# A change to a kernel

A Trainium2 kernel in Tile. Each change is traced through the code before it is run; then its result is given, and at the end why.

## The inputs

From the reference program:

~~~python
D_MODEL = 1024
BATCH = 1
SEQ = 1024
DEPTH = 1
CTX_LEN = 256
GRID_W = 64
D_MIX = 1024
HEAD_DIM = 64
N_Q_HEADS = 8
N_KV_HEADS = 2
Q_PER_KV = N_Q_HEADS // N_KV_HEADS
D_ATTN = N_Q_HEADS * HEAD_DIM
D_KV = N_KV_HEADS * HEAD_DIM
N_GM_GROUPS = 8
GM_GROUP_DIM = 64
D_GM = N_GM_GROUPS * GM_GROUP_DIM
CHUNK = 128
Q_BLOCK = 128
D_IN = D_ATTN + 2 * D_KV + 2 * D_GM
ROPE_THETA = 10000.0
N_EXPERTS = 16
CAPACITY_FACTOR = 2
EXPERT_FF = 2048
EPS = 1e-6
kernel_name = "hybrid_gqa_gmlp_ecmoe_dit_layer"
_drawn_inputs = setup_inputs
def setup_inputs(seed: int = 0) -> dict:
    key = jax.random.key(seed)
    ks = jax.random.split(key, 21)
    f32 = jnp.float32
    L = DEPTH
    def nrm(k, shape, s):
        return jax.random.normal(k, shape, f32) * s
    return {
        "x": nrm(ks[0], (BATCH, SEQ, D_MODEL), 1.0),
        "c": nrm(ks[1], (BATCH, D_MODEL), 1.0),
        "ctx": nrm(ks[2], (BATCH, CTX_LEN, D_MODEL), 1.0),
        "c_ctx": nrm(ks[3], (D_MODEL,), 1.0),
        "w_mod": nrm(ks[4], (L, D_MODEL, 6 * D_MODEL), D_MODEL ** -0.5),
        "b_mod": nrm(ks[5], (L, 6 * D_MODEL), 0.02),
        "g_mix": 1.0 + nrm(ks[6], (L, D_MODEL), 0.02),
        "g_ffn": 1.0 + nrm(ks[7], (L, D_MODEL), 0.02),
        "w_in": nrm(ks[8], (L, D_MODEL, D_IN), D_MODEL ** -0.5),
        "q_gain": 1.0 + nrm(ks[9], (L, HEAD_DIM), 0.02),
        "k_gain": 1.0 + nrm(ks[10], (L, HEAD_DIM), 0.02),
        "v_gain": 1.0 + nrm(ks[11], (L, D_GM), 0.02),
        "w_s": nrm(ks[12], (L, N_GM_GROUPS, CHUNK, CHUNK), CHUNK ** -0.5),
        "b_s": 1.0 + nrm(ks[13], (L, N_GM_GROUPS, CHUNK), 0.02),
        "w_out": nrm(ks[14], (L, D_MIX, D_MODEL), D_MIX ** -0.5),
        "w_router": nrm(ks[15], (L, D_MODEL, N_EXPERTS), D_MODEL ** -0.5),
        "w1": nrm(ks[16], (L, N_EXPERTS, D_MODEL, EXPERT_FF), D_MODEL ** -0.5),
        "w3": nrm(ks[17], (L, N_EXPERTS, D_MODEL, EXPERT_FF), D_MODEL ** -0.5),
        "w2": nrm(ks[18], (L, N_EXPERTS, EXPERT_FF, D_MODEL), EXPERT_FF ** -0.5),
        "g_final": 1.0 + nrm(ks[19], (D_MODEL,), 0.02),
    }
def setup_inputs(seed=0):
    import zlib
    import numpy as np
    out = dict(_drawn_inputs(seed))
    spreads = {}
    factors = {'ctx': 4.481,
     'g_mix': 2.947,
     'g_ffn': 2.778,
     'q_gain': 8.0,
     'k_gain': 8.0,
     'v_gain': 4.111,
     'b_s': 3.405,
     'g_final': 2.832}
    for name, (base, spread) in spreads.items():
        noise = np.random.default_rng([zlib.crc32(name.encode()), seed]).standard_normal(out[name].shape)
        drawn = base * np.exp(spread * noise) if base else spread * noise
        out[name] = __import__('jax').numpy.asarray(drawn.astype(out[name].dtype))
    for name, factor in factors.items():
        out[name] = (out[name] * factor).astype(out[name].dtype)
    return out
~~~

## The kernel

This version passes the check below. Parts that the changes do not touch are left out, as marked.

~~~python
from contextlib import ExitStack
from itertools import chain
import concourse.bass as bass
import concourse.tile as tile
from concourse import mybir
from concourse._compat import with_exitstack
F32 = mybir.dt.float32
F32R = mybir.dt.float32r
BF = mybir.dt.bfloat16
I32 = mybir.dt.int32
AF = mybir.ActivationFunctionType
OP = mybir.AluOpType
AX = mybir.AxisListType
PSUM = bass.MemoryType.PSUM
P = 128
D = 1024
S = 1024
CTX = 256
NT = S // P
NC = CTX // P
NK = NT + NC
DJ = D // P
HD = 64
NQ = 8
NKV = 2
QPK = NQ // NKV
NE = 16
CAP = 128
FF = 2048
EPS = 1e-6
BIG = 4096.0
def rows(ap, r0, nr, c0, nc_):
    w = ap.shape[-1]
    return bass.AP(tensor=ap.tensor, offset=ap.offset + r0 * w + c0,
                   ap=[[w, P], [P * w, nr // P], [1, nc_]])
def bcast(ap, n):
    return bass.AP(tensor=ap.tensor, offset=ap.offset, ap=[[0, P], [1, n]])
@with_exitstack
def layer(ctx: ExitStack, tc: tile.TileContext, a, out, dbg=None):
    nc = tc.nc
    dbg = dbg or {}
    def pool(name, bufs=1, side=None, **kw):
        return tc.alloc_tile_pool(name=name, bufs=bufs, side=side, reuse_waits="tile", **kw)
    acc = tc.dram_tile([S, D], F32, name="acc")
    xn2d = tc.dram_tile([S, D], F32, name="xn2d")
    consts = pool("consts")
    rawp = pool("rawp", 2, side="right")
    whl = pool("whl", 6, side="right")
    def w_pair():
        return [[whl.tile([P, 2, 512], F32R, name=n) for n in ("whi", "wlo")] for _ in range(2)]
    def w_part(pair, jj):
        return [w[:, jj % 2, :] for w in pair[jj // 2]]
    ident = consts.tile([P, P], F32, name="ident")
# ... lines 54 to 56 left out
    sel4 = consts.tile([4, 2], F32, name="sel4")
    nc.vector.tensor_add(sel4, ident[:4, 0:2], ident[:4, 2:4])
    mhalf = consts.tile([P, 20], F32, name="mhalf")
    nc.vector.memset(mhalf, -0.5)
    junk = consts.tile([P, 1], F32, name="junk")
    onec = consts.tile([P, 1], F32, name="onec")
    nc.vector.memset(onec, 1.0)
    def rsqrt_mean(dst, ss, n, w):
        nc.vector.tensor_scalar(dst, ss, 1.0 / n, EPS, op0=OP.mult, op1=OP.add)
        nc.gpsimd.tensor_tensor(dst, dst, mhalf[:, :w], op=OP.pow)
    NV = 32 + 48 + 8
    colv = consts.tile([P, NV], F32, name="colv")
    csil = consts.tile([P, DJ, 2], F32, name="csil")
    c4 = consts.tile([P, DJ, 4], F32R, name="c4")
    modc = consts.tile([P, 16, 2], F32, name="modc")
    modl = consts.tile([P, 32], F32, name="modl")
    B1, B2 = modc[:, 0:8, :], modl[:, 8:16]
    G1 = consts.tile([P, DJ, 2], F32, name="G1")
    G2 = consts.tile([P, DJ], F32, name="G2")
    wr = consts.tile([P, DJ, NE], F32, name="wr")
    brow = consts.tile([P, NE], F32, name="brow")
    affs = consts.tile([P, NT, NE], F32, name="affs")
    gate = consts.tile([P, NE], F32, name="gate")
    idx = consts.tile([P, NE], I32, name="idx")
    mixp = pool("mixp")
    HA = [mixp.tile([P, 2, DJ, P], F32R, name=f"H{i}") for i in range(2)]
    gms = pool("gms")
    def gm_tile(dt):
        return gms.tile([P, 4096], dt, name="gm")
    kvp = pool("kvp")
    K1 = kvp.tile([P, NKV, NK * P], F32R, name="K1")
    V = kvp.tile([P, NK * NKV, HD], F32, name="V")
    cosG, sinG = (kvp.tile([P, NT, 2, 32], F32, name=n) for n in ("cosG", "sinG"))
    QD = [kvp.tile([P, NQ, 2, HD], F32, name="qd")]
    pa = pool("pa", 1)
    HL = [kvp.tile([P, 4, DJ, P], F32R, name="HL0")]
    def h1_tiles(dt):
        return [kvp.tile([P, 4, DJ, P], dt, name=n) for n in ("HL1", "HH1")]
    def h_part(w, t):
        return (HA[t // 2][:, t % 2] if t < 4 else HH1[:, t - 4]) if w == 0 else HL[t // 4][:, t % 4]
# ... lines 97 to 100 left out
    vecs = xs.tile([NV, P], F32, name="vecs")
    nc.scalar.activation(csil[:, 0, 0:1], onec, AF.Silu)
    for r0, n, src in ((0, 8, "c"), (8, 8, "c_ctx")):
        nc.sync.dma_start(vecs[r0:r0 + n], a[src].rearrange("(r p) -> r p", p=P))
    pv = psA.tile([P, 512], F32, name="tp", bufs=3)
# ... lines 106 to 108 left out
    nc.vector.tensor_sub(c4[:, :, 2:4], csil, c4[:, :, 0:2].bitcast(F32))
    def split_to(hi, lo, src, eng=None):
        nc.scalar.copy(hi, src)
        (eng or nc.vector).tensor_tensor(lo, src, hi.bitcast(F32), op=OP.subtract)
    XS = {}
    gm4 = gm_tile(F32)
    def x_load(kt):
        XS[kt] = gm4[:, (kt - 4) * D:(kt - 3) * D] if 4 <= kt < 8 else xs.tile(
            [P, D], F32, name="x", bufs=4)
        nc.sync.dma_start(XS[kt], a["x"][kt * P:(kt + 1) * P, :] if kt < NT else
                          a["ctx"][(kt - NT) * P:(kt - NT + 1) * P, :])
    def x_prep(kt):
        x = XS[kt]
        jk = xs.tile([P, D], BF, name="jk")
        r = xs.tile([P, 1], F32, name="r", bufs=3)
        nc.scalar.activation(jk, x, AF.Square, accum_out=r)
        rsqrt_mean(r, r, D, 1)
        yield
        nc.vector.tensor_scalar(x, x, r, None, op0=OP.mult)
        yield
    def x_steps(kts):
        gs = [x_prep(kt) for kt in kts]
        next(gs[0])
        for g, g2 in zip(gs, gs[1:] + [iter(())]):
            next(g2, None)
            yield
            next(g)
            yield
    def modulate(g, n, j):
        i = 1 if g == 2 else 0
        pt = psA.tile([P, 512], F32, name="tp", bufs=3)[:, :n * P]
        for t in range(n):
            nc.tensor.transpose(pt[:, t * P:(t + 1) * P], XS[g * 4 + t][:, j * P:(j + 1) * P], ident)
        h = xs.tile([P, 512], F32, name="h", bufs=2)[:, :n * P]
        pv, hv = (w.rearrange("p (t c) -> p t c", t=n) for w in (pt, h))
        parts = [(slice(0, 2), HA[0]), (slice(2, 4), HA[1])] if g == 0 else [(slice(0, n), HH1 if g == 1 else HHC)]
        for t, hi in parts:
            nc.scalar.activation(hi[:, :, j, :], pv[:, t], AF.Identity, scale=G1[:, j, i:i + 1], bias=B1[:, j, i:i + 1])
        nc.vector.tensor_scalar(h, pt, G1[:, j, i:i + 1], B1[:, j, i:i + 1], op0=OP.mult, op1=OP.add)
        for t, hi in parts:
            nc.vector.tensor_sub(HL[g][:, t, j, :], hv[:, t], hi[:, :, j, :].bitcast(F32))
    def kv_group(g, side, steps):
        n = 2 if g == 2 else 4
        ps = [psA.tile([P, 512], F32, name="pj", bufs=4) for _ in range(n)]
# ... lines 153 to 169 left out
    pm1 = psA.tile([P, 512], F32, name="pk", bufs=1)[:, :32].rearrange("p (b i) -> p b i", i=2)
    wraw = [rawp.tile([P, 4, 512], F32, name="raw") for _ in range(2)]
# ... lines 172 to 174 left out
    wraw += [rawp.tile([P, 4, 512], F32, name="raw") for _ in range(2)]
    CB = (2, 3, 0, 1)
    def mod_load(n):
        nc.sync.dma_start(wraw[n], rows(a["w_mod"], n % 2 * 512, 512, CB[n // 2] * 512, 512))
    def mod_rows(n):
        jh = n % 2
        if jh == 0:
            XS["pr"] = psA.tile([P, 512], F32, name="pj", bufs=4)
        pr = XS["pr"]
        pair = w_pair()
        for h in range(2):
            split_to(*pair[h], wraw[n][:, h * 2:h * 2 + 2, :])
        for jj in range(4):
# ... lines 188 to 191 left out
    def mod_columns(n, pr):
        mr = xs.tile([P, 512], F32, name="h", bufs=2)[:4]
        nc.vector.tensor_copy(mr, pr[:4, :])
        for b in range(4):
            nc.tensor.matmul(pm1[:, CB[n] * 4 + b, :], mr[:, b * P:(b + 1) * P], sel4, start=True, stop=True)
    for n in range(2):
        mod_load(n)
    for r0, nr, src in ((16, 8, "g_mix"), (24, 8, "g_ffn"), (32, 48, "b_mod"), (80, 8, "b_s")):
# ... lines 200 to 207 left out
    pr = None
    for n in range(8):
        mod_rows(n)
        if n == 2:
            pv = psA.tile([P, 512], F32, name="tp", bufs=3)
# ... lines 213 to 217 left out
        pr = XS["pr"]
# ... lines 219 to 240 left out
    wraw = [rawp.tile([P, 4, 512], F32, name="raw") for _ in range(2)]
    wb = [w_pair() for _ in range(2)]
    for jh in range(2):
        nc.sync.dma_start(wraw[jh], rows(a["w_in"], jh * 512, 512, c0, 512))
    def w_steps():
        for jh in range(2):
            for jj in range(4):
                split_to(*w_part(wb[jh], jj), wraw[jh][:, jj, :], nc.gpsimd)
                yield
    wkv = [[w.rearrange("p a b -> p (a b)").rearrange("p (j c) -> p j c", j=4) for w in h] for h in wkv]
    cosT, sinT = (pa.tile([P, NT, 32], F32, name=n) for n in ("cosT", "sinT"))
    qgb = pa.tile([P, 2, 32], F32, name="qgb")
    kgb = pa.tile([P, HD], F32, name="kgb")
    vgb = pa.tile([P, 512], F32, name="vgb")
    wsT = pa.tile([P, 8, P], F32, name="wsT")
    kraw = pa.tile([P, NK, NKV, HD], F32, name="kraw")
# ... lines 257 to 264 left out
    HHC = gmc[:, 0]
# ... lines 266 to 273 left out
    wsr = pq_.tile([P, 8, P], F32, name="kr")
    nc.sync.dma_start(wsr, a["w_s"].rearrange("g i j -> i g j"))
    NS = 3 * NT
    C0 = (768 + 512, 768, 0)
    plan = {}
    def at(s, k, f, *args):
        plan.setdefault((s, k), []).append((f, args))
    wst = [wb, [None, None], [None, None]]
    wrest = rawp.tile([P, 4, 512], F32, name="raw")
    def w_load(n, jh, jj):
        r0 = jh * 512 + jj * P
        nc.sync.dma_start(wrest[:, jj, :], a["w_in"][r0:r0 + P, C0[n]:C0[n] + 512])
    def w_split(n, jh, jj):
        if jj == 0:
            wst[n][jh] = w_pair()
        split_to(*w_part(wst[n][jh], jj), wrest[:, jj, :], nc.vector if jh and jj % 2 == 0 else nc.gpsimd)
    for n in (1, 2):
        s0 = (n - 1) * NT
        for jj in range(4):
# ... lines 293 to 296 left out
    wg = rawp.tile([P, 4, 512], F32, name="raw")
    gs = {}
    def g_load(n):
        if n < 64:
            cb, j = divmod(n, DJ)
            nc.sync.dma_start(wg[:, n % 4, :], a["w_mod"][j * P:(j + 1) * P, 2048 + cb * 512:2560 + cb * 512])
    def g_unit(n):
        cb, j = divmod(n, DJ)
        if n < 64:
            if j == 0:
                gs[cb] = pq_.tile([P, 512], F32, name="g", bufs=2)
# ... lines 308 to 312 left out
        if j == 2 and cb:
            gs["pm"] = psA.tile([P, 512], F32, name="pk", bufs=1)
# ... lines 315 to 330 left out
    def k_norm(step):
        kv = kraw.rearrange("p t g d -> p (t g) d")
        if step == 0:
            ks["big"] = pq_.tile([P, NK, NKV, HD], F32, name="big")
            ks["ss"] = pq_.tile([P, NK * NKV], F32, name="kss")
# ... lines 336 to 344 left out
        if step == 4:
            ks["kr"] = pq_.tile([P, NT, NKV * 2, 32], F32, name="kr")
# ... lines 347 to 359 left out
    def k_pair(t2, step):
        if step == 0:
            kd = ks["kd"] = pq_.tile([P, 2, NKV, 2, HD], F32, name="vp")
# ... lines 363 to 366 left out
        if step == 1:
            pk = psA.tile([P, 512], F32, name="tp", bufs=3)
# ... lines 369 to 383 left out
    def ws_transposed():
        for h in range(2):
            pw = psA.tile([P, 512], F32, name="tp", bufs=3)
            for g in range(4):
                nc.tensor.transpose(pw[:, g * P:(g + 1) * P], wsr[:, h * 4 + g, :], ident)
            nc.scalar.copy(wsT[:, h * 4:h * 4 + 4, :], pw.rearrange("p (g i) -> p g i", g=4))
    at(0, 7, ws_transposed)
    ps = {}
    vst = {}
    def v_norm(t):
        vg = vst[t] = pq_.tile([P, 512], F32, name="vv", bufs=2)
        nc.scalar.activation(vg, ps[t], AF.Gelu)
        sq = pq_.tile([P, 512], BF, name="jk")
        r = vst["r", t] = pq_.tile([P, 1], F32, name="r", bufs=2)
        nc.scalar.activation(sq, vg, AF.Square, accum_out=r)
        rsqrt_mean(r, r, 512, 1)
    def v_gain(t):
        if t % 2 == 0:
            vst["vp"] = pq_.tile([P, 8, 2, 64], F32, name="vp")
        nc.vector.scalar_tensor_tensor(vst["vp"][:, :, t % 2, :], vst[t].rearrange("p (g d) -> p g d", g=8),
                                       vst["r", t], vgb.rearrange("p (g d) -> p g d", g=8), op0=OP.mult, op1=OP.mult)
    def v_mix(t, hf):
        pm = vst["pm", hf] = psA.tile([P, 512], F32, name="tp", bufs=3).rearrange("p (g s d) -> p g s d", g=4, s=2)
        for gg in range(4):
            nc.tensor.matmul(pm[:, gg], wsT[:, hf * 4 + gg, :], vst["vp"][:, hf * 4 + gg], start=True, stop=True)
    def v_bias(t, hf):
        for s_ in range(2):
            nc.vector.tensor_tensor(
                gmall[t + s_].rearrange("p (g d) -> p g d", g=8)[:, hf * 4:hf * 4 + 4, :], vst["pm", hf][:, :, s_, :],
                bsc[:, hf * 4:hf * 4 + 4].unsqueeze(2).to_broadcast([P, 4, 64]), op=OP.add)
# ... lines 414 to 422 left out
    def u_gate(s):
        u = pq_.tile([P, 512], F32, name="vv", bufs=2)
        nc.scalar.activation(u, ps[s], AF.Gelu)
        nc.gpsimd.tensor_tensor(gmall[s - NT], gmall[s - NT], u, op=OP.mult)
# ... lines 427 to 429 left out
    def q_tables():
        g = qgb[:, None].to_broadcast([P, NT, 2, 32])
        nc.gpsimd.tensor_tensor(cosG, cosT.unsqueeze(2).to_broadcast([P, NT, 2, 32]), g, op=OP.mult)
        nc.gpsimd.tensor_tensor(sinG, sinT.unsqueeze(2).to_broadcast([P, NT, 2, 32]), g, op=OP.mult)
    at(14, 7, q_tables)
    qst = {}
    def q_norm(t):
        if t == 0:
            qst["tmp"] = pq_.tile([P, NK, NKV, HD], F32, name="big").rearrange("p t g d -> p (t g d)")
        sq = qst["tmp"][:, :512]
        nc.scalar.activation(sq, ps[2 * NT + t], AF.Square)
        ss = qst["ss", t] = kvp.tile([P, NQ], F32, name="ss", bufs=2)
        nc.vector.tensor_reduce(out=ss, in_=sq.rearrange("p (h d) -> p h d", h=NQ), axis=AX.X, op=OP.add)
        rsqrt_mean(ss, ss, HD, NQ)
    def q_gain(t):
        if t < NT - 1:
            qn = pq_.tile([P, NQ, HD], F32, name="vv", bufs=2)
        else:
            qn = pb_.tile([P, 512], F32, name="pf", bufs=4).rearrange("p (h d) -> p h d", h=NQ)
# ... lines 449 to 457 left out
    def q_rotate(t):
        qn = qst[t]
        xv = qn.rearrange("p h (s i) -> p h s i", s=2)
        if t % 4 == 0:
            w = mixp.tile([P, 2048], F32, name=f"H{t // 4}")
            qall.extend(w[:, i * 512:(i + 1) * 512] for i in range(4))
        dv = qall[t].rearrange("p (h s i) -> p h s i", h=NQ, s=2)
        ts = qst["tmp"][:, 512:1024] if t < NT - 1 else pb_.tile([P, 512], F32, name="pf", bufs=4)
# ... lines 466 to 478 left out
    def small_loads():
        nc.sync.dma_start(qgb.rearrange("p s i -> p (s i)"), bcast(a["q_gain"], HD))
        nc.sync.dma_start(wr, a["w_router"].rearrange("(j p) e -> p j e", p=P))
# ... lines 482 to 484 left out
    QAB = [[hflat[0][:, 2560:3072], hflat[0][:, 3072:3584]], [hflat[0][:, 3584:], hflat[1][:, 3584:]]]
    VH, VL = (hflat[i][:, :(1 + 2 * NK * NKV) * HD] for i in (1, 2))
    def k_second(g):
        nc.scalar.copy(K2[:HD, g], K1[:HD, g])
    def k_ones():
        nc.gpsimd.memset(K2[HD:].bitcast(F32), 1.0 / HD)
    def exp_table():
        nc.scalar.activation(junk, onec, AF.Exp)
    def v_ones():
        for w, val in ((VH, 1.0), (VL, 0.0)):
            w = w.rearrange("p (b d) -> p b d", d=HD)
            nc.gpsimd.memset(w[:, ::2, :].bitcast(F32), val)
    def v_split():
        hi, lo = (w.rearrange("p (b d) -> p b d", d=HD)[:, 1::2, :] for w in (VH, VL))
        split_to(hi, lo, V)
# ... lines 500 to 505 left out
    HORD = (0, 2, 1, 3)
    U = {}
    def head(u, psum, tags):
        ptile = lambda k: psum.tile([P, 512], F32, name=tags[k][0], bufs=tags[k][1])
# ... lines 510 to 520 left out
        QA, QB = QAB[0][u % 2], QAB[1][u % 2]
# ... lines 522 to 524 left out
        mx = kvp.tile([P, QPK, 3], F32, name="mx", bufs=2)
# ... lines 526 to 542 left out
        m4 = kvp.tile([P, QPK], F32, name="m4", bufs=2)
# ... lines 544 to 552 left out
    def head0(n):
        for _ in range(n):
            next(h0, None)
# ... lines 556 to 558 left out
    for s in range(NS):
        n, t = divmod(s, NT)
        p = ps[s] = psA.tile([P, 512], F32, name="pj", bufs=4)
# ... lines 562 to 570 left out
        for f, args in plan[sk]:
# ... lines 572 to 579 left out
    psA.release()
    def dump(name, tl):
        if name in dbg:
            nc.gpsimd.dma_start(dbg[name], tl)
    psB = pool("psB", 1, space=PSUM)
    gtp = pool("gtp", side="right")
    gt1b = pb_.tile([P, D], F32, name="gt1b")
    gt2b = gtp.tile([P, D], F32, name="gt2b")
    def gates():
        nc.vector.scalar_tensor_tensor(G2, modl[:, 16:24], 1.0, gffnc, op0=OP.add, op1=OP.mult)
        pr = psB.tile([P, 512], F32, name="tp", bufs=2)
# ... lines 591 to 594 left out
        nc.vector.tensor_tensor(wr, wr, G2.unsqueeze(2).to_broadcast([P, DJ, NE]), op=OP.mult)
        yield
        for c0, dst in ((0, gt1b), (24, gt2b)):
            for hf in range(2):
                pb = psB.tile([P, 512], F32, name="tp", bufs=2)
# ... lines 600 to 604 left out
    def scores(u, kt):
        QA, QB = U[u]
        g = u % NKV
        pst = psB.tile([P, 512], F32, name="st", bufs=2)
        nc.tensor.matmul(pst, K1[:, g, kt * P:(kt + 1) * P], QA, start=True, stop=False)
        nc.tensor.matmul(pst, K2[:, g, kt * P:(kt + 1) * P], QB, start=False, stop=True)
        pf = pb_.tile([P, 512], F32, name="pf", bufs=4)
        nc.scalar.activation(pf, pst, AF.Exp, scale=HD ** -0.5)
        ph = pb_.tile([P, 512], F32R, name="ph", bufs=LAG + 1)
# ... lines 614 to 617 left out
        pl = pb_.tile([P, 512], F32R, name="pl", bufs=LAG + 1)
        (nc.vector if kt in PL_DVE else nc.gpsimd).tensor_tensor(pl, pf, ph.bitcast(F32), op=OP.subtract)
        return ph, pl
    def values(u, k, ph, pl):
        t, g = divmod(u, NKV)
        if k == 0:
            U["po", u] = psB.tile([P, 512], F32, name="po", bufs=2)
# ... lines 625 to 631 left out
        if k == NK - 1:
            del U["po", u], U[u]
            rec = pb_.tile([P, 256], F32, name="rec", bufs=1)
# ... lines 635 to 641 left out
    def w_out(cb, jh, later=None):
        raw = rawp.tile([P, 4, 512], F32, name="raw")
# ... lines 644 to 646 left out
        for jj in range(4):
# ... lines 648 to 656 left out
    NU = NT * NKV
    LAG = 4
    PL_DVE = (2, 6)
# ... lines 660 to 687 left out
    rt = pool("rt", side="right")
    psC = pool("psC", 1, space=PSUM)
    pc_ = pool("pc", 1)
    w4 = [raw4.tile([P, 4, 512], F32R, name="raw") for _ in range(2)]
    wob[1][1] = [[w[:, h * 2:h * 2 + 2, :] for w in w4] for h in range(2)]
    for jj in range(4):
        split_to(*w_part(wob[1][1], jj), wlast[0][:, jj, :])
    upper = pc_.tile([P, P], BF, name="upper")
# ... lines 696 to 698 left out
    ones_bf = pc_.tile([P, P], BF, name="ones_bf")
    nc.vector.memset(ones_bf, 1.0)
    slots = rt.tile([P, CAP], F32, name="slots")
    nc.gpsimd.iota(slots, pattern=[[1, CAP]], base=-int(BIG), channel_multiplier=0,
                   allow_small_or_imprecise_dtypes=True)
    info = rt.tile([P, NT, NE, 5], BF, name="info")
    pos = rt.tile([P, NT, NE], F32, name="pos")
    for t in range(NT):
        nc.vector.memset(info[:, t, :, 0:1], float(t))
    pio = pc_.tile([P, 1], F32, name="pio")
    nc.gpsimd.iota(pio, pattern=[[0, 1]], base=0, channel_multiplier=1, allow_small_or_imprecise_dtypes=True)
    nc.vector.tensor_copy(info[:, :, :, 1], pio[:, :, None].to_broadcast([P, NT, NE]))
    def cleaners(x, n):
        d = n // 2
        while d:
            y = pc_.tile([NE, CAP], F32, name="bit", bufs=4)
            xv, yv = (v.rearrange("e (b s d) -> e b s d", s=2, d=d) for v in (x, y))
            nc.vector.tensor_tensor(yv[:, :, 0, :], xv[:, :, 0, :], xv[:, :, 1, :], op=OP.max)
            nc.vector.tensor_tensor(yv[:, :, 1, :], xv[:, :, 0, :], xv[:, :, 1, :], op=OP.min)
            x = y
            d //= 2
            yield
        return x
    TOP = {}
    def sort_chunk(t, src):
        h = CAP // 2
        l = pc_.tile([NE, CAP], F32, name="l", bufs=2)
# ... lines 726 to 734 left out
        x = pc_.tile([NE, CAP], F32, name="bit", bufs=4)
# ... lines 736 to 739 left out
        if 0 < t < NT - 1:
            y = pc_.tile([NE, CAP], F32, name="bit", bufs=4)
# ... lines 742 to 744 left out
        if t < NT - 1:
            y = pc_.tile([NE, CAP], F32, name="top", bufs=2)
# ... lines 747 to 750 left out
    def c_load(t):
        xr = pc_.tile([P, D], F32, name="xr", bufs=3)
        nc.sync.dma_start(xr, a["x"][t * P:(t + 1) * P, :])
        mh = pc_.tile([P, DJ, P], F32R, name="mh", bufs=2)
        ml = pc_.tile([P, DJ, P], F32R, name="ml", bufs=2)
        split_to(mh[:, :4, :], ml[:, :4, :], qall[t].rearrange("p (j t) -> p j t", j=4), nc.gpsimd)
        pt = psC.tile([P, 512], F32, name="tp", bufs=2)
        for jj in range(4):
            nc.tensor.transpose(pt[:, jj * P:(jj + 1) * P], gmall[t][:, jj * P:(jj + 1) * P], ident)
        split_to(mh[:, 4:, :], ml[:, 4:, :], pt.rearrange("p (j t) -> p j t", j=4))
        return xr, mh, ml
    def c_proj(ps, mh, ml, cb, js):
        for j in js:
            hi, lo = w_part(wob[cb][j // 4], j % 4)
            nc.tensor.matmul(ps, mh[:, j, :], hi, start=(j == 0), stop=False)
            nc.tensor.matmul(ps, mh[:, j, :], lo, start=False, stop=False)
            nc.tensor.matmul(ps, ml[:, j, :], hi, start=False, stop=(j == DJ - 1))
    def c_half(t, cb, ps, xr, sq):
        sl = slice(cb * 512, (cb + 1) * 512)
        nc.vector.tensor_add(xr[:, sl], ps, xr[:, sl])
        jk = pc_.tile([P, 512], BF, name="jk", bufs=1)
# ... lines 772 to 776 left out
        TOP["pow"] = nc.gpsimd.tensor_tensor(sq[:, 2:3], sq[:, 1:2], mhalf[:, :1], op=OP.pow)
        nc.scalar.dma_start(acc[t * P:(t + 1) * P, :], xr)
        xn = pc_.tile([P, D], F32, name="xn", bufs=2)
        (nc.vector if t == NT - 1 else nc.gpsimd).tensor_scalar(xn, xr, sq[:, 2:3], None, op0=OP.mult)
        nc.scalar.dma_start(xn2d[t * P:(t + 1) * P, :], xn)
    def c_logits(hf, xr, pl):
        pt = psC.tile([P, 512], F32, name="tp", bufs=2)
        for jj in range(4):
            nc.tensor.transpose(pt[:, jj * P:(jj + 1) * P], xr[:, (hf * 4 + jj) * P:(hf * 4 + jj + 1) * P], ident)
        xT = pc_.tile([P, 4, P], F32, name="xT", bufs=2)
        (nc.vector if hf else nc.scalar).__getattribute__("tensor_copy" if hf else "copy")(
            xT, pt.rearrange("p (j t) -> p j t", j=4))
        for jj in range(4):
            j = hf * 4 + jj
            nc.tensor.matmul(pl[:, :NE], xT[:, jj, :], wr[:, j, :], start=(j == 0), stop=(j == DJ - 1))
    def c_soft(t, pl, r, dst):
        lg = pc_.tile([P, NE], F32, name="lg", bufs=2)
        st = pc_.tile([P, 4], F32, name="stt", bufs=2)
        nc.vector.scalar_tensor_tensor(lg, pl[:, :NE], r, brow, op0=OP.mult, op1=OP.add)
        nc.vector.tensor_reduce(out=st[:, 0:1], in_=lg, axis=AX.X, op=OP.max, negate=True)
        nc.scalar.activation(lg, lg, AF.Exp, bias=st[:, 0:1], accum_out=st[:, 1:2])
        nc.vector.reciprocal(st[:, 2:3], st[:, 1:2])
        nc.vector.tensor_scalar(affs[:, t, :], lg, st[:, 2:3], None, op0=OP.mult)
        pT = psC.tile([P, 512], F32, name="pr", bufs=3)
        nc.tensor.transpose(pT[:NE, :P], affs[:, t, :], ident)
        nc.vector.tensor_copy(dst, pT[:NE, :P])
    ld, run = {0: c_load(0)}, iter(())
    back = None
    for t in range(NT + 1):
        if t < NT:
            xr, mh, ml = ld.pop(t)
            ps = psC.tile([P, 512], F32, name="pj", bufs=3)
            c_proj(ps, mh, ml, 0, range(DJ))
        if back is not None:
            tb, xb, pb, sqb = back
            c_logits(1, xb, pb)
            dst = pc_.tile([NE, CAP], F32, name="adst", bufs=2)
            c_soft(tb, pb, sqb[:, 2:3], dst)
            run = chain(run, sort_chunk(tb, dst))
        if t < NT:
            sq = pc_.tile([P, 4], F32, name="sq", bufs=3)
            c_half(t, 0, ps, xr, sq)
            ps = psC.tile([P, 512], F32, name="pj", bufs=3)
            c_proj(ps, mh, ml, 1, range(4))
            pl = psC.tile([P, 512], F32, name="pr", bufs=3)
# ... lines 822 to 832 left out
    def parts(dst3, src):
        t1 = pc_.tile([P, NT, NE], F32, name="pos2")
        nc.vector.tensor_copy(dst3[:, :, :, 2], src)
        nc.vector.tensor_sub(t1, src, dst3[:, :, :, 2])
        nc.vector.tensor_copy(dst3[:, :, :, 3], t1)
        nc.vector.tensor_sub(t1, t1, dst3[:, :, :, 3])
        nc.vector.tensor_copy(dst3[:, :, :, 4], t1)
    parts(info, affs)
    mm = pc_.tile([NE, CAP + 1], F32, name="mm")
# ... lines 842 to 844 left out
    vstar = pc_.tile([NE, 1], F32, name="vstar")
    nc.vector.tensor_reduce(out=vstar, in_=mm, axis=AX.X, op=OP.max)
    pth = psC.tile([P, 512], F32, name="pr", bufs=3)
    nc.tensor.transpose(pth[:, 0:NE], vstar.to_broadcast([NE, P]), ident[:NE, :NE])
    ge = pc_.tile([P, NT, 2, NE], BF, name="ge")
# ... lines 850 to 852 left out
    pp_ = psC.tile([P, 512], F32, name="pr", bufs=3)
    pn = psC.tile([P, 512], F32, name="pr", bufs=3)
    ppv = pp_[:, :NT * 2 * NE].rearrange("p (t a e) -> p t (a e)", t=NT, a=2)
    gev = ge.rearrange("p t a e -> p t (a e)")
    nc.tensor.matmul(ppv, upper, gev, start=True, stop=False, skip_group_check=True)
    for c in range(NT - 1):
        nc.tensor.matmul(ppv[:, c + 1:, :], ones_bf, gev[:, c:c + 1, :].to_broadcast([P, NT - 1 - c, 2 * NE]),
                         start=False, stop=(c == NT - 2), skip_group_check=True)
    for c in range(NT):
        nc.tensor.matmul(pn[:, :NE], ones_bf, gev[:, c, :NE], start=(c == 0), stop=(c == NT - 1))
    above = pc_.tile([P, 1, NE], F32, name="above")
    nc.vector.tensor_copy(above[:, 0, :], pn[:, :NE])
    pos2 = pc_.tile([P, NT, NE], F32, name="pos2")
    nc.vector.scalar_tensor_tensor(pos, ppv[:, :, :NE], -BIG, ge[:, :, 0, :], op0=OP.add, op1=OP.mult)
    nc.vector.tensor_tensor(pos2, ppv[:, :, NE:], above.to_broadcast([P, NT, NE]), op=OP.add)
    nc.vector.scalar_tensor_tensor(pos2, pos2, -BIG, ge[:, :, 1, :], op0=OP.add, op1=OP.mult)
    nc.vector.tensor_add(pos, pos, pos2)
    dump("aff", affs)
    psC.release()
    pc_.release()
    gms.release()
    mixp.release()
    psD = pool("psD", 1, space=PSUM)
    raw3 = pool("raw3", 7)
    pd = pool("pd", 1)
    after_pow = TOP["pow"].ins
    turn = {"r": 0, "n": 0}
    RAWS = (rawp,) * 2 + (raw2,) * 3 + (raw3,) * 4 + (raw4,) * 2 + (raw3,) * 3
    def raw_tile():
        turn["r"] += 1
        return RAWS[(turn["r"] - 1) % len(RAWS)].tile([P, 4, 512], F32, name="raw")
    def block(src):
        raw = raw_tile()
        v = raw if src.shape[1] == 4 else raw.rearrange("p a b -> p (a b)").rearrange("p (j c) -> p j c", j=2)
        nc.sync.dma_start(v, src)
        pair = w_pair()
        if turn["n"] < 3:
            for j in range(4):
                with tc.issue_after(after_pow):
                    split_to(*w_part(pair, j), raw[:, j, :], nc.gpsimd)
        else:
            for h in range(2):
                split_to(*pair[h], raw[:, h * 2:h * 2 + 2, :])
        turn["n"] += 1
        return pair
    sel = rt.tile([P, NE, 5], F32, name="sel")
    def choose(e0, e1):
        px = psD.tile([P, 512], F32, name="tp", bufs=2)
        pxv = px[:, :NE * 5].rearrange("p (e k) -> p e k", e=NE)
        for e in range(e0, e1):
            oh = rt.tile([P, NT, CAP], BF, name="oh", bufs=1)
            nc.vector.tensor_tensor(oh, slots[:, None, :].to_broadcast([P, NT, CAP]),
                                    pos[:, :, e:e + 1].to_broadcast([P, NT, CAP]), op=OP.is_equal)
            for c in range(NT):
                nc.tensor.matmul(pxv[:, e, :], oh[:, c, :], info[:, c, e, :], start=(c == 0), stop=(c == NT - 1),
                                 skip_group_check=True)
        es = slice(e0, e1)
        nc.vector.tensor_copy(sel[:, es, :], pxv[:, es, :])
        nc.vector.scalar_tensor_tensor(idx[:, es], sel[:, es, 0], float(P), sel[:, es, 1], op0=OP.mult, op1=OP.add)
        nc.vector.tensor_add(gate[:, es], sel[:, es, 2], sel[:, es, 3])
        nc.vector.tensor_add(gate[:, es], gate[:, es], sel[:, es, 4])
    def gather(e):
        xe = pd.tile([P, D], F32, name="xe", bufs=1)
        nc.gpsimd.indirect_dma_start(out=xe, out_offset=None, in_=xn2d,
                                     in_offset=bass.IndirectOffsetOnAxis(ap=idx[:, e:e + 1], axis=0))
        xh = pd.tile([P, DJ, P], F32R, name="xh", bufs=2)
        xl = pd.tile([P, DJ, P], F32R, name="xl", bufs=2)
        for hf in range(2):
            hs = slice(hf * 4, hf * 4 + 4)
            pt = psD.tile([P, 512], F32, name="tp", bufs=2)
            for jj in range(4):
                nc.tensor.transpose(pt[:, jj * P:(jj + 1) * P], xe[:, (hf * 4 + jj) * P:(hf * 4 + jj + 1) * P], ident)
            xf = pd.tile([P, 4, P], F32, name="xf", bufs=2)
            for jj in range(4):
                j, p = hf * 4 + jj, pt[:, jj * P:(jj + 1) * P]
                if hf:
                    nc.vector.tensor_scalar(xf[:, jj, :], p, G2[:, j:j + 1], B2[:, j:j + 1], op0=OP.mult, op1=OP.add)
                else:
                    nc.scalar.activation(xf[:, jj, :], p, AF.Identity, scale=G2[:, j:j + 1], bias=B2[:, j:j + 1])
            split_to(xh[:, hs, :], xl[:, hs, :], xf)
        return xh, xl
    def up(e, q):
        xh, xl = XE[e]
        ps = [psD.tile([P, 512], F32, name=f"p{i}", bufs=2) for i in (1, 3)]
        for jh in range(2):
            for p, w in zip(ps, ("w1", "w3")):
                pair = block(rows(a[w][e], jh * 512, 512, q * 512, 512))
                for jj in range(4):
                    j = jh * 4 + jj
                    hi, lo = w_part(pair, jj)
                    nc.tensor.matmul(p, xh[:, j, :], hi, start=(j == 0), stop=False)
                    nc.tensor.matmul(p, xh[:, j, :], lo, start=False, stop=False)
                    nc.tensor.matmul(p, xl[:, j, :], hi, start=False, stop=(j == DJ - 1))
        return ps
    def down(e, q, p1, p3):
        s = pd.tile([P, 512], F32, name="s", bufs=1)
        nc.scalar.activation(s, p1, AF.Silu)
        nc.vector.tensor_mul(s, s, p3)
        pt = psD.tile([P, 512], F32, name="tp", bufs=2)
        for i in range(4):
            nc.tensor.transpose(pt[:, i * P:(i + 1) * P], s[:, i * P:(i + 1) * P], ident)
        th = pd.tile([P, 4, P], F32R, name="th", bufs=1)
        tl = pd.tile([P, 4, P], F32R, name="tl", bufs=1)
        split_to(th, tl, pt.rearrange("p (j t) -> p j t", j=4))
        if q == 0:
            PY[e] = [psD.tile([P, 512], F32, name=f"py{i}", bufs=1) for i in range(2)]
        py = PY[e]
        for fh in range(2):
            pair = block(rows(a["w2"][e], q * 512 + fh * 256, 256, 0, D))
            for ff in range(2):
                f = fh * 2 + ff
                hi, lo = (w.rearrange("p a b -> p (a b)") for w in pair[ff])
                fst, lst = q == 0 and f == 0, q == 3 and f == 3
                for cb in range(2):
                    sl = slice(cb * 512, (cb + 1) * 512)
                    nc.tensor.matmul(py[cb], th[:, f, :], hi[:, sl], start=fst, stop=False)
                    nc.tensor.matmul(py[cb], th[:, f, :], lo[:, sl], start=False, stop=False)
                    nc.tensor.matmul(py[cb], tl[:, f, :], hi[:, sl], start=False, stop=lst)
        if q < 3:
            return
        ye = pd.tile([P, D], F32, name="xe", bufs=1)
        for cb in range(2):
            sl = slice(cb * 512, (cb + 1) * 512)
            nc.vector.scalar_tensor_tensor(ye[:, sl], py[cb], gate[:, e:e + 1], gt2b[:, sl], op0=OP.mult, op1=OP.mult)
        nc.gpsimd.indirect_dma_start(out=acc, out_offset=bass.IndirectOffsetOnAxis(ap=idx[:, e:e + 1], axis=0),
                                     in_=ye, in_offset=None, compute_op=OP.add)
        del XE[e], PY[e]
    choose(0, 1)
    XE, PY = {0: gather(0)}, {}
    prev = None
    for i in range(NE * 4):
        e, q = divmod(i, 4)
        ps = up(e, q)
        if e == 0 and q < 3:
            choose(1 + 5 * q, 6 + 5 * q)
        if prev is not None:
            down(*prev)
        prev = (e, q, *ps)
        if q == 2 and e + 1 < NE:
            XE[e + 1] = gather(e + 1)
    down(*prev)
    pd.release()
    pe = pool("pe", 1)
    gfb = pe.tile([P, D], F32, name="gfb")
    nc.gpsimd.dma_start(gfb, bcast(a["g_final"], D))
    for t in range(NT):
        y = pe.tile([P, D], F32, name="y", bufs=4)
        nc.sync.dma_start(y, acc[t * P:(t + 1) * P, :])
        j = pe.tile([P, D], F32, name="j", bufs=2)
        r = pe.tile([P, 1], F32, name="r", bufs=2)
# ... lines 1003 to 1005 left out
        nc.scalar.dma_start(out[t * P:(t + 1) * P, :], y)
    for p in (pe, raw3, psD, rt, raw4, raw2, gtp, whl, rawp, consts):
        p.release()
_INS = {"x": (S, D), "c": (D,), "ctx": (CTX, D), "c_ctx": (D,), "w_mod": (D, 6 * D), "b_mod": (6 * D,),
        "g_mix": (D,), "g_ffn": (D,), "w_in": (D, 1792), "q_gain": (HD,), "k_gain": (HD,), "v_gain": (512,),
        "w_s": (8, P, P), "b_s": (8 * P,), "w_out": (D, D), "w_router": (D, NE), "w1": (NE, D, FF),
        "w3": (NE, D, FF), "w2": (NE, FF, D), "g_final": (D,)}
def _tables(np):
    inv = np.float32(10000.0) ** (-np.arange(16, dtype=np.float32) / np.float32(16))
    n = np.arange(S)
    ang = np.concatenate([(n // 64).astype(np.float32)[:, None] * inv,
                          (n % 64).astype(np.float32)[:, None] * inv], axis=1).astype(np.float32)
    lay = lambda t: np.ascontiguousarray(t.astype(np.float32).reshape(NT, P, 32).transpose(1, 0, 2))
    return {"cos_t": lay(np.cos(ang)), "sin_t": lay(np.sin(ang))}
def kernel(**inputs):
# ... lines 1021 to 1027 left out
    for name, v in host.items():
        arrays[f"in_{name}_dram"] = v
        aps[name] = nc.dram_tensor(f"in_{name}_dram", v.shape, mybir.dt.from_np(v.dtype), kind="ExternalInput").ap()
    out = nc.dram_tensor("out_0_dram", (S, D), F32, kind="ExternalOutput").ap()
# ... lines 1032 to 1036 left out
~~~

## The check

Each version is built for the chip and then run in the instruction-level simulator with its race detector on. The run must end, and the outputs must be finite and agree with the reference within bounds. A version can fail by a data race, a semaphore race, a deadlock, NaN or inf, wrong values, a read of memory that it has not written, or a refusal by the build. The simulator fills memory that was never written with NaN and refuses most reads of bytes that still belong to an earlier tile. Tile gives a tile its slot at its first write; tiles of one tag take their slots in the order in which the code first writes them, while other ready work may be reordered; a deadlock over slots is found when the kernel is built.

## Change 1, to the kernel above

~~~diff
--- before.py
+++ after.py
@@ -875,122 +875,170 @@
     psD = pool("psD", 1, space=PSUM)
     raw3 = pool("raw3", 7)
     pd = pool("pd", 1)
-    after_pow = TOP["pow"].ins
-    turn = {"r": 0, "n": 0}
+    mD = tc.manual_schedule()
+    mD.__enter__()
     RAWS = (rawp,) * 2 + (raw2,) * 3 + (raw3,) * 4 + (raw4,) * 2 + (raw3,) * 3
-    def raw_tile():
-        turn["r"] += 1
-        return RAWS[(turn["r"] - 1) % len(RAWS)].tile([P, 4, 512], F32, name="raw")
-    def block(src):
-        raw = raw_tile()
-        v = raw if src.shape[1] == 4 else raw.rearrange("p a b -> p (a b)").rearrange("p (j c) -> p j c", j=2)
-        nc.sync.dma_start(v, src)
-        pair = w_pair()
-        if turn["n"] < 3:
-            for j in range(4):
-                with tc.issue_after(after_pow):
-                    split_to(*w_part(pair, j), raw[:, j, :], nc.gpsimd)
+    NQT = NE * 4
+    sel = rt.tile([P, NE, 5], F32, name="sel")
+    BLK, HALF = [], []
+    for i in range(NQT + 1):
+        if i < NQT:
+            e, q = divmod(i, 4)
+            for w in ("w1", "w3"):
+                for jh in range(2):
+                    HALF += [(len(BLK), hf, i, w, jh * 2 + hf) for hf in range(2)]
+                    BLK.append(rows(a[w][e], jh * 512, 512, q * 512, 512))
+        if i:
+            e, q = divmod(i - 1, 4)
+            for fh in range(2):
+                HALF += [(len(BLK), hf, i, "w2", fh * 2 + hf) for hf in range(2)]
+                BLK.append(rows(a["w2"][e], q * 512 + fh * 256, 256, 0, D))
+    raws, pairs = {}, {}
+    def load(n):
+        if n < len(BLK):
+            raws[n] = RAWS[n % len(RAWS)].tile([P, 4, 512], F32, name="raw")
+            src = BLK[n]
+            nc.sync.dma_start(raws[n] if src.shape[1] == 4 else raws[n].rearrange("p a b -> p (a b)").rearrange(
+                "p (j c) -> p j c", j=2), src)
+    def split(m, eng=None):
+        if m < len(HALF):
+            n, hf = HALF[m][:2]
+            pairs[m] = [whl.tile([P, 2, 512], F32R, name=nm) for nm in ("whi", "wlo")]
+            if eng is None:
+                split_to(*pairs[m], raws[n][:, hf * 2:hf * 2 + 2, :])
+            else:
+                for j in range(2):
+                    split_to(*(w[:, j, :] for w in pairs[m]), raws[n][:, hf * 2 + j, :], eng)
+            if hf:
+                del raws[n]
+                load(n + len(RAWS))
+    for n in range(len(RAWS)):
+        load(n)
+    for m in range(6):
+        split(m, nc.gpsimd)
+    def choose(e):
+        px = psD.tile([P, 512], F32, name="tp", bufs=2)
+        oh = rt.tile([P, NT, CAP], BF, name="oh", bufs=1)
+        nc.vector.tensor_tensor(oh, slots[:, None, :].to_broadcast([P, NT, CAP]),
+                                pos[:, :, e:e + 1].to_broadcast([P, NT, CAP]), op=OP.is_equal)
+        for c in range(NT):
+            nc.tensor.matmul(px[:, :5], oh[:, c, :], info[:, c, e, :], start=(c == 0), stop=(c == NT - 1))
+        nc.vector.tensor_copy(sel[:, e, :], px[:, :5])
+        nc.vector.scalar_tensor_tensor(idx[:, e:e + 1], sel[:, e, 0:1], float(P), sel[:, e, 1:2], op0=OP.mult, op1=OP.add)
+        nc.vector.tensor_add(gate[:, e:e + 1], sel[:, e, 2:3], sel[:, e, 3:4])
+        nc.vector.tensor_add(gate[:, e:e + 1], gate[:, e:e + 1], sel[:, e, 4:5])
+    XE, G = {}, {}
+    def gather(e):
+        G["xe"] = pd.tile([P, D], F32, name="xe", bufs=1)
+        nc.gpsimd.indirect_dma_start(out=G["xe"], out_offset=None, in_=xn2d,
+                                     in_offset=bass.IndirectOffsetOnAxis(ap=idx[:, e:e + 1], axis=0))
+    def x_turn(e, hf):
+        if hf == 0:
+            XE[e] = [pd.tile([P, DJ, P], F32R, name=n, bufs=2) for n in ("xh", "xl")]
+        G["pt", hf] = psD.tile([P, 512], F32, name="tp", bufs=2)
+        for jj in range(4):
+            nc.tensor.transpose(G["pt", hf][:, jj * P:(jj + 1) * P],
+                                G["xe"][:, (hf * 4 + jj) * P:(hf * 4 + jj + 1) * P], ident)
+    def x_scale(hf):
+        xf = G["xf", hf] = pd.tile([P, 4, P], F32, name="xf", bufs=2)
+        for jj in range(4):
+            j, p = hf * 4 + jj, G["pt", hf][:, jj * P:(jj + 1) * P]
+            if hf:
+                nc.vector.tensor_scalar(xf[:, jj, :], p, G2[:, j:j + 1], B2[:, j:j + 1], op0=OP.mult, op1=OP.add)
+            else:
+                nc.scalar.activation(xf[:, jj, :], p, AF.Identity, scale=G2[:, j:j + 1], bias=B2[:, j:j + 1])
+    def x_split(e, hf):
+        hs = slice(hf * 4, hf * 4 + 4)
+        split_to(XE[e][0][:, hs, :], XE[e][1][:, hs, :], G["xf", hf])
+    def silu(i):
+        s = G["s"] = pd.tile([P, 512], F32, name="s", bufs=1)
+        nc.scalar.activation(s, PS[i][0], AF.Silu)
+    def hidden(i):
+        nc.vector.tensor_mul(G["s"], G["s"], PS[i][1])
+    def h_turn(i):
+        G["ph"] = psD.tile([P, 512], F32, name="tp", bufs=2)
+        for k in range(4):
+            nc.tensor.transpose(G["ph"][:, k * P:(k + 1) * P], G["s"][:, k * P:(k + 1) * P], ident)
+    def h_high():
+        G["th"], G["tl"] = (pd.tile([P, 4, P], F32R, name=n, bufs=1) for n in ("th", "tl"))
+        nc.scalar.copy(G["th"], G["ph"].rearrange("p (j t) -> p j t", j=4))
+    def h_low():
+        nc.vector.tensor_sub(G["tl"], G["ph"].rearrange("p (j t) -> p j t", j=4), G["th"].bitcast(F32))
+    def y_scale(e, cb):
+        if cb == 0:
+            G["ye"] = pd.tile([P, D], F32, name="xe", bufs=1)
+        sl = slice(cb * 512, (cb + 1) * 512)
+        nc.vector.scalar_tensor_tensor(G["ye"][:, sl], PY[e][cb], gate[:, e:e + 1], gt2b[:, sl], op0=OP.mult, op1=OP.mult)
+    def y_add(e):
+        nc.gpsimd.indirect_dma_start(out=acc, out_offset=bass.IndirectOffsetOnAxis(ap=idx[:, e:e + 1], axis=0),
+                                     in_=G["ye"], in_offset=None, compute_op=OP.add)
+    plan = {}
+    PS, PY = {}, {}
+    for i in range(NQT):
+        at(i, 5, silu, i)
+        at(i, 9, hidden, i)
+        at(i, 11, h_turn, i)
+        at(*((i + 1, 0) if i < NQT - 1 else (i, 11)), h_high)
+        at(*((i + 1, 2) if i < NQT - 1 else (i, 11)), h_low)
+    for e in range(NE):
+        if e < NE - 1:
+            at(4 * e + 5, 0, y_scale, e, 0)
+            at(4 * e + 5, 1, y_scale, e, 1)
+            at(4 * e + 5, 1, y_add, e)
+        if e:
+            at(e - 1, 3, choose, e)
+            at(4 * e - 3, 6, gather, e)
+            for hf in range(2):
+                at(4 * e - 2, 4 + hf, x_turn, e, hf)
+                at(4 * e - 2, 6 + hf, x_scale, hf)
+                at(4 * e - 2, 8 + hf, x_split, e, hf)
+    choose(0)
+    gather(0)
+    for hf in range(2):
+        x_turn(0, hf)
+        x_scale(hf)
+        x_split(0, hf)
+    LA = 4
+    k, now = 0, 0
+    for h, (n, hf, i, w, part) in enumerate(HALF):
+        if i != now:
+            for k in range(k, 12):
+                for f, args in plan.pop((now, k), ()):
+                    f(*args)
+            k, now = 0, i
+        if h + LA >= 6:
+            split(h + LA)
+        pr = pairs.pop(h)
+        if w == "w2":
+            e, q = divmod(i - 1, 4)
+            if q == 0 and part == 0:
+                PY[e] = [psD.tile([P, 512], F32, name=f"py{c}", bufs=1) for c in range(2)]
+            hi, lo = (x.rearrange("p a b -> p (a b)") for x in pr)
+            th, tl = G["th"][:, part, :], G["tl"][:, part, :]
+            fst, lst = q == 0 and part == 0, q == 3 and part == 3
+            for cb in range(2):
+                sl = slice(cb * 512, (cb + 1) * 512)
+                nc.tensor.matmul(PY[e][cb], th, hi[:, sl], start=fst, stop=False)
+                nc.tensor.matmul(PY[e][cb], th, lo[:, sl], start=False, stop=False)
+                nc.tensor.matmul(PY[e][cb], tl, hi[:, sl], start=False, stop=lst)
         else:
-            for h in range(2):
-                split_to(*pair[h], raw[:, h * 2:h * 2 + 2, :])
-        turn["n"] += 1
-        return pair
-    sel = rt.tile([P, NE, 5], F32, name="sel")
-    def choose(e0, e1):
-        px = psD.tile([P, 512], F32, name="tp", bufs=2)
-        pxv = px[:, :NE * 5].rearrange("p (e k) -> p e k", e=NE)
-        for e in range(e0, e1):
-            oh = rt.tile([P, NT, CAP], BF, name="oh", bufs=1)
-            nc.vector.tensor_tensor(oh, slots[:, None, :].to_broadcast([P, NT, CAP]),
-                                    pos[:, :, e:e + 1].to_broadcast([P, NT, CAP]), op=OP.is_equal)
-            for c in range(NT):
-                nc.tensor.matmul(pxv[:, e, :], oh[:, c, :], info[:, c, e, :], start=(c == 0), stop=(c == NT - 1),
-                                 skip_group_check=True)
-        es = slice(e0, e1)
-        nc.vector.tensor_copy(sel[:, es, :], pxv[:, es, :])
-        nc.vector.scalar_tensor_tensor(idx[:, es], sel[:, es, 0], float(P), sel[:, es, 1], op0=OP.mult, op1=OP.add)
-        nc.vector.tensor_add(gate[:, es], sel[:, es, 2], sel[:, es, 3])
-        nc.vector.tensor_add(gate[:, es], gate[:, es], sel[:, es, 4])
-    def gather(e):
-        xe = pd.tile([P, D], F32, name="xe", bufs=1)
-        nc.gpsimd.indirect_dma_start(out=xe, out_offset=None, in_=xn2d,
-                                     in_offset=bass.IndirectOffsetOnAxis(ap=idx[:, e:e + 1], axis=0))
-        xh = pd.tile([P, DJ, P], F32R, name="xh", bufs=2)
-        xl = pd.tile([P, DJ, P], F32R, name="xl", bufs=2)
-        for hf in range(2):
-            hs = slice(hf * 4, hf * 4 + 4)
-            pt = psD.tile([P, 512], F32, name="tp", bufs=2)
-            for jj in range(4):
-                nc.tensor.transpose(pt[:, jj * P:(jj + 1) * P], xe[:, (hf * 4 + jj) * P:(hf * 4 + jj + 1) * P], ident)
-            xf = pd.tile([P, 4, P], F32, name="xf", bufs=2)
-            for jj in range(4):
-                j, p = hf * 4 + jj, pt[:, jj * P:(jj + 1) * P]
-                if hf:
-                    nc.vector.tensor_scalar(xf[:, jj, :], p, G2[:, j:j + 1], B2[:, j:j + 1], op0=OP.mult, op1=OP.add)
-                else:
-                    nc.scalar.activation(xf[:, jj, :], p, AF.Identity, scale=G2[:, j:j + 1], bias=B2[:, j:j + 1])
-            split_to(xh[:, hs, :], xl[:, hs, :], xf)
-        return xh, xl
-    def up(e, q):
-        xh, xl = XE[e]
-        ps = [psD.tile([P, 512], F32, name=f"p{i}", bufs=2) for i in (1, 3)]
-        for jh in range(2):
-            for p, w in zip(ps, ("w1", "w3")):
-                pair = block(rows(a[w][e], jh * 512, 512, q * 512, 512))
-                for jj in range(4):
-                    j = jh * 4 + jj
-                    hi, lo = w_part(pair, jj)
-                    nc.tensor.matmul(p, xh[:, j, :], hi, start=(j == 0), stop=False)
-                    nc.tensor.matmul(p, xh[:, j, :], lo, start=False, stop=False)
-                    nc.tensor.matmul(p, xl[:, j, :], hi, start=False, stop=(j == DJ - 1))
-        return ps
-    def down(e, q, p1, p3):
-        s = pd.tile([P, 512], F32, name="s", bufs=1)
-        nc.scalar.activation(s, p1, AF.Silu)
-        nc.vector.tensor_mul(s, s, p3)
-        pt = psD.tile([P, 512], F32, name="tp", bufs=2)
-        for i in range(4):
-            nc.tensor.transpose(pt[:, i * P:(i + 1) * P], s[:, i * P:(i + 1) * P], ident)
-        th = pd.tile([P, 4, P], F32R, name="th", bufs=1)
-        tl = pd.tile([P, 4, P], F32R, name="tl", bufs=1)
-        split_to(th, tl, pt.rearrange("p (j t) -> p j t", j=4))
-        if q == 0:
-            PY[e] = [psD.tile([P, 512], F32, name=f"py{i}", bufs=1) for i in range(2)]
-        py = PY[e]
-        for fh in range(2):
-            pair = block(rows(a["w2"][e], q * 512 + fh * 256, 256, 0, D))
-            for ff in range(2):
-                f = fh * 2 + ff
-                hi, lo = (w.rearrange("p a b -> p (a b)") for w in pair[ff])
-                fst, lst = q == 0 and f == 0, q == 3 and f == 3
-                for cb in range(2):
-                    sl = slice(cb * 512, (cb + 1) * 512)
-                    nc.tensor.matmul(py[cb], th[:, f, :], hi[:, sl], start=fst, stop=False)
-                    nc.tensor.matmul(py[cb], th[:, f, :], lo[:, sl], start=False, stop=False)
-                    nc.tensor.matmul(py[cb], tl[:, f, :], hi[:, sl], start=False, stop=lst)
-        if q < 3:
-            return
-        ye = pd.tile([P, D], F32, name="xe", bufs=1)
-        for cb in range(2):
-            sl = slice(cb * 512, (cb + 1) * 512)
-            nc.vector.scalar_tensor_tensor(ye[:, sl], py[cb], gate[:, e:e + 1], gt2b[:, sl], op0=OP.mult, op1=OP.mult)
-        nc.gpsimd.indirect_dma_start(out=acc, out_offset=bass.IndirectOffsetOnAxis(ap=idx[:, e:e + 1], axis=0),
-                                     in_=ye, in_offset=None, compute_op=OP.add)
-        del XE[e], PY[e]
-    choose(0, 1)
-    XE, PY = {0: gather(0)}, {}
-    prev = None
-    for i in range(NE * 4):
-        e, q = divmod(i, 4)
-        ps = up(e, q)
-        if e == 0 and q < 3:
-            choose(1 + 5 * q, 6 + 5 * q)
-        if prev is not None:
-            down(*prev)
-        prev = (e, q, *ps)
-        if q == 2 and e + 1 < NE:
-            XE[e + 1] = gather(e + 1)
-    down(*prev)
+            if w == "w1" and part == 0:
+                PS[i] = [psD.tile([P, 512], F32, name=f"p{c}", bufs=2) for c in (1, 3)]
+            p = PS[i][w == "w3"]
+            xh, xl = XE[i // 4]
+            for jj in range(2):
+                j = part * 2 + jj
+                hi, lo = (x[:, jj, :] for x in pr)
+                nc.tensor.matmul(p, xh[:, j, :], hi, start=(j == 0), stop=False)
+                nc.tensor.matmul(p, xh[:, j, :], lo, start=False, stop=False)
+                nc.tensor.matmul(p, xl[:, j, :], hi, start=False, stop=(j == DJ - 1))
+        for f, args in plan.pop((i, k), ()):
+            f(*args)
+        k += 1
+    for cb in range(2):
+        y_scale(NE - 1, cb)
+    y_add(NE - 1)
+    mD.__exit__(None, None, None)
     pd.release()
     pe = pool("pe", 1)
     gfb = pe.tile([P, D], F32, name="gfb")
~~~

### Trace

1. Hunk inventory (one hunk).
- `mD = tc.manual_schedule()` is entered and exited around the expert phase; `after_pow`, `turn`, `issue_after`, `raw_tile`, `block`, `up` and `down` go.
- `BLK`/`HALF`, `load`, `split`: tag `raw` over rawp, raw2, raw3 and raw4; tags `whi`/`wlo` (6 slots each).
- `choose(e)` handles one expert: psD `tp`, `oh`, and one column of `sel`, `idx`, `gate`.
- `gather`, `x_turn`, `x_scale`, `x_split`: tags `xe`, `tp`, `xf`, `xh`, `xl`.
- `silu`, `hidden`, `h_turn`, `h_high`, `h_low`: `s`, `tp`, `th`, `tl`.
- `y_scale`, `y_add`: `py0/py1`, `xe`, DRAM `acc`.
- A new `plan` keyed (i, k), and a main loop over `HALF`.

2. Names. Does `at` fill the new dict? `at` closes over the layer's variable `plan`, and `plan = {}` rebinds that same variable before the new `at` calls. The setdefault therefore lands in the new dict. `HALF` tuples are (n, hf, i, w, part), and `split` takes the first two. `PS`, `PY`, `XE` and `G` are bound before any call that reads them. The printed code after the phase uses none of the removed names.

3. Counts. i=0 has 8 halves (w1 parts 0-3, w3 parts 0-3); i=1..63 have 12 (the last four are w2); i=64 has 4. The total is 8 + 63*12 + 4 = 768 = 64*8 + 64*4. For i=0, k stops at 8. On the change to i=1, `for k in range(k, 12)` drains (0,9) and (0,11), so `hidden` and `h_turn` of 0 are emitted. For i=63, k reaches 12, nothing remains, and k returns to 0.

4. Weight halves. For w1, raw columns `hf*2:hf*2+2` of block jh hold j = jh*4 + hf*2 + jj, and the code uses `j = part * 2 + jj` with part = jh*2+hf: the same value. For w2 the [P,4,512] raw viewed as [P,2,1024] puts f-block hf in those two columns. Flattened `hi` is [P,1024], and `th[:, part, :]` with part = fh*2+hf names the same 128 rows. p1 starts at j=0 and stops at j=7. py starts at q=0, part 0 and stops at q=3, part 3. Indexing closes.

5. Could `whi`/`wlo` slots lock? Splits 0..5 fill six slots. At h=2, split(6) needs the slot of half 0, whose matmuls were written at h=0. In general split(h+4) needs the slot of h-2. At h=400 it needs 398; at h=764 `split(768)` is skipped by `m < len(HALF)`. Every releasing reader precedes the request in code order. The first six wait on earlier holders from phase C, whose matmuls also stand earlier.

6. Raw slots. `RAWS` has 14 entries: rawp 2, raw2 3, raw3 7, raw4 2. `load(n + 14)` is issued after the second split of n, in the same pool, and blocks are split in order, so each pool rotates in order. raw3 positions 5,6,7,8,11,12,13 are seven and then repeat. The w4 tiles in raw4 have their `c_proj` readers earlier in the code. No load waits on something written later.

7. Hidden chain, middle trip i=10. `silu(10)` at (10,5) follows w1's stop at k=3; `hidden` at (10,9) follows w3's stop at k=7; `h_turn` is at (10,11). `h_high` is at (11,0) and `h_low` at (11,2), ahead of w2 at i=11, k=8. Is the single `th` slot free at (11,0)? Its previous readers are w2 of quarter 9, at i=10, k=8..11, already emitted. `s` is rewritten at (11,5), after `h_turn(10)`. Last trip: `h_turn`, `h_high` and `h_low` of 63 all sit at (63,11) in that appended order, after w2 of 62 at k=11 and before i=64. Closed.

8. Two `tp` slots. Within one i: `ph` of i-1 lives until k=2, `choose` at k=3 opens and closes, `x_turn` at k=4,5 live until scales at k=6,7, and `h_turn` comes at k=11. `x_turn(e,0)` meets a closed `ph`, `x_turn(e,1)` a closed `choose` tile, and `h_turn` a scaled `pt`. Where no choose or x_turn exists, only `ph` alternates. Banks: tp 2 + p1 2 + p3 2 + py 2 = 8, exactly PSUM's eight.

9. Expert input. `choose(1)` at (0,3), `gather(1)` at (1,6), x_turn/scale/split at (2,4..9), first use at i=4. For e=15: choose at (14,3), gather at (57,6), split at (58,9), use at i=60. `xh`/`xl` with two slots: expert e takes the slot of e-2, last read at i=4e-5, before i=4e-2. `xf` has two slots, both consumed by k=9.

10. Single `xe` slot, shared by gathers and `ye`. For e=2: `y_scale(0)` and `y_add(0)` at (5,0),(5,1); `gather(2)` at (5,6); its transposes at (6,4),(6,5); then `y_scale(1)` at (9,0). The order alternates with every reader emitted before the next writer. `G["ye"]` and `G["xe"]` are separate keys, so neither name is overwritten early. The gather waits for y_add's completion as a slot reuse, not for queue order.

11. Output banks. py of expert e ends at i=4e+4, k=11; `y_scale(e)` is at (4e+5,0) and (4e+5,1); py of e+1 first writes at i=4e+5, k=8. With one slot each, that is in order. Expert 15 is scaled after the loop, after i=64. `gate` and `idx` columns for e are written by `choose(e)` long before.

12. Accumulation bits. Do interleaved groups clear one another? Groups in p1, p3, py0, py1 and tp occupy different banks; the Trainium skill's PSUM page gives a start matmul's clearing as the output's own bank and quadrants. Only `choose` opens a group in `px`, and it finishes before the read of `px[:, :5]`. No unwritten column is read.

13. Operand rules. `hidden`, `h_low` and `y_scale` each take one PSUM tensor, within the VectorE limit on that page. GpSimd's new splits use SBUF raws only. The `choose` matmul is BF by BF to five fp32 columns; `idx[:, e:e+1]` and `sel[:, e, 0:1]` are both [P,1]. SBUF tiles keep their former sizes, so no space grows.

14. Removed `issue_after`. It ordered early GpSimd subtracts behind the last pow. Data order rests on raw and whl tile dependencies, not on that edge. A written-order schedule that also covered the earlier work would put that work first. How `manual_schedule` treats already traced instructions is not printed; no cycle follows from the printed lines.

15. `acc`: successive accumulate DMAs and phase C's `acc` writes touch one DRAM tile, and Tile orders accesses to it by semaphore. The Trainium skill's DMA page requires such a completion wait for accumulating DMAs; the per-tile tracking supplies it, and the final reads of `acc` come after.

16. Weighing: no fault found. The riskiest access is the single `xe` slot alternating between gather and output; `at(4 * e - 3, 6, gather, e)` after `at(4 * e + 5, 1, y_add, e)` closes it. The remaining risk is the builder's manual schedule at its boundary, with a slot deadlock the likeliest form. The forecast is a pass.

Verdict before the run: it passes the check (chance of passing: 80 in 100).

### Result

The version passed the check.

## Why change 1 passed

A near version read memory that it had not written, or went out of bounds:

~~~text
RuntimeError: Attempt to read data for sbuf tensor tl_17280 (id: 3239) accessed memory that's potentially conflicting with
  - tl_17152 (line 963, id: 3214)
~~~

From that version to this one:

~~~diff
--- before.py
+++ after.py
@@ -979,6 +979,6 @@
         at(i, 9, hidden, i)
         at(i, 11, h_turn, i)
-        at(i + 1, 0, h_high)
-        at(i + 1, 2, h_low)
+        at(*((i + 1, 0) if i < NQT - 1 else (i, 11)), h_high)
+        at(*((i + 1, 2) if i < NQT - 1 else (i, 11)), h_low)
     for e in range(NE):
         if e < NE - 1:
~~~

The tightest place is the last quarter's `th`/`tl`. For i = 0..62, `h_high` and `h_low` run at (i+1, 0) and (i+1, 2), ahead of w2 at k = 8..11. But i = 64 holds only four w2 halves, at k = 0..3, and `plan.pop((i, k), ())` runs after that k's matmuls.

`at(*((i + 1, 0) if i < NQT - 1 else (i, 11)), h_high)` and its `h_low` twin move quarter 63's pair to (63, 11). They follow `h_turn` in the list and the last w2 read of quarter 62, and precede i = 64.

The near version had plain `at(i + 1, 0, h_high)` and `at(i + 1, 2, h_low)`. By the printed order, k = 0 of i = 64 would use quarter 62's `th`/`tl`. Then `h_high` rebinds both names but writes only `th`, so k = 1 reads a `tl` not yet written.

The message fits: a read of `tl_17280` meets bytes of `tl_17152`. Likely these are quarters 63 and 62, sharing the one `tl` slot. The code gives the order; the check's ban on reading an earlier tile's bytes decides.

The single `xe` slot also holds: `y_add(e)` at (4e+5, 1) precedes `gather(e+2)` at (4e+5, 6).

On a chip. No chip run of this version is shown, and a pass in the simulator leaves that open.

The trace in hindsight. The forecast was right. Step 7 decided it, by walking the last trip to (63,11).

Step 8's "`x_turn(e,1)` a closed `choose` tile" holds inside the loop only for e = 1..4, since there `choose` runs at i = 0..14. For e = 5..15 the two `x_turn` tiles meet the `ph` of quarters 4e-4 and 4e-3, both closed.

Step 16's "`at(4 * e - 3, 6, gather, e)` after `at(4 * e + 5, 1, y_add, e)`" is false for one and the same e: `gather(e)` stands eight quarters earlier. The gather that follows `y_add(e)` is that of e+2, as step 10 shows for `gather(2)`.

Steps 14 and 15 rested on builder behaviour not printed; the pass settles the `manual_schedule` doubt for this build and simulator run only.

To carry over. When a software pipeline puts a stage's producer in the next trip, check the final trip: if it has fewer slots and begins with the consumer, the producer must be emitted before that trip starts.
